# A change to a kernel

A Trainium2 kernel in raw Bass. Each change is traced through the code before it is run; then its result is given, and at the end why.

## The inputs

From the reference program:

~~~python
D_MODEL = 1024
BATCH = 1
SEQ = 512
DEPTH = 1
DEC_BATCH = 8
DEC_SEQ = 8
PAST_LEN = 4096
PAGE_SIZE = 128
D_MIX = D_MODEL
D_A = D_MIX // 2
D_B = D_MIX - D_A
GROUP_DIM = 64
N_GROUPS_A = D_A // GROUP_DIM
N_GROUPS_B = D_B // GROUP_DIM
CONV_A = 3
CONV_B = 31
IN_COLS = 3 * D_A + 2 * D_B
N_EXPERT_GROUPS = 4
EXPERTS_PER_GROUP = 8
N_EXPERTS = N_EXPERT_GROUPS * EXPERTS_PER_GROUP
TOP_K_FINE = 2
D_EXPERT = D_MODEL // 4
RMS_EPS = 1e-6
LN_EPS = 1e-5
kernel_name = "hymba_conv_hier_moe_step"
_drawn_inputs = setup_inputs
def setup_inputs(seed: int = 0) -> dict:
    key = jax.random.key(seed)
    ks = jax.random.split(key, 24)
    f32 = jnp.float32
    nrm = lambda k, shape, s: jax.random.normal(k, shape, f32) * s
    return {
        "x_prompt": nrm(ks[0], (BATCH, SEQ, D_MODEL), 1.0),
        "x_sample": nrm(ks[1], (DEC_BATCH, DEC_SEQ, D_MODEL), 1.0),
        "state_conv_a": nrm(ks[2], (DEPTH, DEC_BATCH, CONV_A - 1, D_A), 1.0),
        "state_conv_b": nrm(ks[3], (DEPTH, DEC_BATCH, CONV_B - 1, D_B), 1.0),
        "g_mix": 1.0 + nrm(ks[4], (DEPTH, D_MODEL), 0.02),
        "w_in": nrm(ks[5], (DEPTH, D_MODEL, IN_COLS), D_MODEL ** -0.5),
        "conv_a_w": nrm(ks[6], (DEPTH, CONV_A, D_A), CONV_A ** -0.5),
        "conv_b_w": nrm(ks[7], (DEPTH, CONV_B, D_B), CONV_B ** -0.5),
        "conv_b_bias": nrm(ks[8], (DEPTH, D_B), 0.02),
        "ln_g": 1.0 + nrm(ks[9], (DEPTH, D_B), 0.02),
        "ln_b": nrm(ks[10], (DEPTH, D_B), 0.02),
        "w_out": nrm(ks[11], (DEPTH, D_MIX, D_MODEL), D_MIX ** -0.5),
        "g_ffn": 1.0 + nrm(ks[12], (DEPTH, D_MODEL), 0.02),
        "w_coarse": nrm(ks[13], (DEPTH, D_MODEL, N_EXPERT_GROUPS), D_MODEL ** -0.5),
        "b_coarse": nrm(ks[14], (DEPTH, N_EXPERT_GROUPS), 0.01),
        "w_fine": nrm(ks[15], (DEPTH, N_EXPERT_GROUPS, D_MODEL, EXPERTS_PER_GROUP), D_MODEL ** -0.5),
        "b_fine": nrm(ks[16], (DEPTH, N_EXPERT_GROUPS, EXPERTS_PER_GROUP), 0.01),
        "w_gate": nrm(ks[17], (DEPTH, N_EXPERTS, D_MODEL, D_EXPERT), D_MODEL ** -0.5),
        "w_up": nrm(ks[18], (DEPTH, N_EXPERTS, D_MODEL, D_EXPERT), D_MODEL ** -0.5),
        "w_down": nrm(ks[19], (DEPTH, N_EXPERTS, D_EXPERT, D_MODEL), D_EXPERT ** -0.5),
        "g_final": 1.0 + nrm(ks[20], (D_MODEL,), 0.02),
    }
def setup_inputs(seed=0):
    import zlib
    import numpy as np
    out = dict(_drawn_inputs(seed))
    spreads = {}
    factors = {'conv_b_bias': 3.144,
     'ln_g': 8.981,
     'ln_b': 3.759,
     'b_coarse': 11.549,
     'b_fine': 13.663,
     'g_final': 25.722,
     'g_ffn': 3.09}
    for name, (base, spread) in spreads.items():
        noise = np.random.default_rng([zlib.crc32(name.encode()), seed]).standard_normal(out[name].shape)
        drawn = base * np.exp(spread * noise) if base else spread * noise
        out[name] = __import__('jax').numpy.asarray(drawn.astype(out[name].dtype))
    for name, factor in factors.items():
        out[name] = (out[name] * factor).astype(out[name].dtype)
    return out
~~~

## The kernel

This version passes the check below. Parts that the changes do not touch are left out, as marked.

~~~python
import concourse.bass as bass
from concourse import mybir
from contextlib import ExitStack
D = 1024
P = 128
KC = D // P
SEQ = 512
NS, SL = 8, 8
NTOK = SEQ + NS * SL
NT = (NTOK + P - 1) // P
TROWS = [min(P, NTOK - t * P) for t in range(NT)]
CUT = [slice(0, 2 * P), slice(2 * P, NTOK)]
LEN = [2 * P, NTOK - 2 * P]
DA = 512
CC = DA // P
KA, KB = 3, 31
HA, HB = KA - 1, KB - 1
UA = HA + SEQ + NS * (HA + SL)
UB = HB + SEQ + NS * (HB + SL)
SA, SB = HA + SEQ, HB + SEQ
WA, WB = HA + SL, HB + SL
NG, EG = 4, 8
NE = NG * EG
F = 256
T = 64
NSLOT = 6
WR = 2 * NG + NE
NEVER = -3.0e38
NPAIR = NE // 2
NBLK = NPAIR + NE + (2 * NTOK - NE * (T // 2 + 1)) // T
NIDX = NBLK + 4
PAD = 2048
QR = NS * HB // 2
# ... lines 34 to 36 left out
def build_step(nc, a, out):
# ... lines 38 to 41 left out
    AX = mybir.AxisListType
    y_prompt, y_sample, na_p, nb_p, na_s, nb_s = out
    ctx = ExitStack()
    with ctx:
        def sb(name, shape, dt=fp32):
            return ctx.enter_context(nc.sbuf_tensor(name, shape, dt))
        def sem(name):
            return ctx.enter_context(nc.semaphore(name))
# ... lines 50 to 52 left out
        PART = KC * F
        RX = sb("region_x", [P, NT * D])
        RH = sb("region_h", [P, NT * D])
        RW = sb("region_w", [P, 5 * KC * DA])
        SLOT0 = sb("slot0", [P, 3 * PART])
        ub_t = sb("ub", [P, CC * UB])
        ua_t = sb("ua", [P, CC * UA])
        z_t = sb("z", [P, KC * NTOK])
        x_in = RX[:, :].rearrange("p (t d) -> p t d", t=NT)
        hT = RH[:, 0:KC * NTOK].rearrange("p (k n) -> p k n", k=KC)
        x1 = RH[:, :].rearrange("p (t d) -> p t d", t=NT)
        SEC = KC * DA
        sec = {n: RW[:, i * SEC:(i + 1) * SEC].rearrange("p (k n) -> p k n", k=KC)
               for i, n in enumerate(["vb", "gb", "c", "va", "b"])}
        w_out_sb = RW[:, 0:2 * SEC].rearrange("p (k n) -> p k n", k=KC)
        places = [(SLOT0, 0, SLOT0, 2 * PART),
                  (RW, 2 * SEC, RW, 2 * SEC + 2 * PART), (RW, 2 * SEC + 3 * PART, RW, 2 * SEC + 5 * PART),
                  (RW, 0, RW, 2 * PART), (z_t, 0, RW, 3 * PART),
                  (RX, D, ub_t, D)]
        slot_gu = [reg[:, lo:lo + 2 * PART] for reg, lo, _, _ in places]
        slot_dn = [reg[:, lo:lo + PART] for _, _, reg, lo in places]
        ub = ub_t[:, :].rearrange("p (c n) -> p c n", c=CC)
        ua = ua_t[:, :].rearrange("p (c n) -> p c n", c=CC)
        z = z_t[:, :].rearrange("p (c n) -> p c n", c=KC)
        xn = z_t[:, 0:2 * D].rearrange("p (b d) -> p b d", b=2)
        sqj = z_t[:, 2 * D:3 * D]
        st = [RX[:, i * NTOK:(i + 1) * NTOK] for i in range(5)]
        tA = RX[:, 5 * NTOK:5 * NTOK + UA]
        tB = RX[:, 5 * NTOK + UA:5 * NTOK + 2 * UA]
        rs = RX[:, 5 * NTOK + 2 * UA:6 * NTOK + 2 * UA]
        conv_odd = rs[:, 0:SEQ]
        conv_prod = slot_dn[0][:, 0:NS * SL * KB]
        sq = ub_t[:, 0:CC * NTOK].rearrange("p (c n) -> p c n", c=CC)
# ... lines 86 to 92 stand in the diff
        sg_m = ua_t[:, 0:P]
        hid = ua_t[:, P:2 * P]
        hidT = ua_t[:, 2 * P:3 * P]
        yg = [[(SLOT0 if k == 0 else RW)[:, t * D:(t + 1) * D] for t in range(NT)] for k in range(2)]
        ident = sb("ident", [P, P])
        lnmean = sb("lnmean", [P, P])
        before = sb("before", [P, P], bf16)
        onesb = sb("onesb", [P, P], bf16)
        pst = sb("pst", [P, DA])
        prow = pst[0:KB + KA + 3, :]
        grow = sb("grow", [2 * KC, P])
        par = sb("par", [P, CC * (KB + KA + 3)])
        gains = sb("gains", [P, 2 * KC])
        gmix, gffn_k = gains[:, 0:KC], gains[:, KC:2 * KC]
        sa_rows = sb("sa_rows", [NS * HA, DA])
        sb_rows = sb("sb_rows", [P, 2 * DA])
        st_b = sb_rows
# ... lines 110 to 116 stand in the diff
        small = sb("small", [P, 64])
        lg = sb("lg", [P, NT * WR])
        RTW = 900
        rt = sb("rt", [P, RTW])
        rti = sb("rti", [P, 160], i32)
        rtu = sb("rtu", [P, 32 + 8 * NT], u32)
        maskb = sb("maskb", [P, NT * NE], bf16)
        gidx = sb("gidx", [T, NIDX], u32)
        sidx = sb("sidx", [P, NIDX], u32)
        gcol = sb("gcol", [T, 2], u32)
        scol = sb("scol", [P, 2], u32)
        bound = sb("bound", [1, NE + 4], i32)
# ... lines 129 to 135 stand in the diff
            return parv[:, c, j:j + 1]
        def wA(c, j):
            return parv[:, c, KB + j:KB + j + 1]
        ps = [ctx.enter_context(nc.psum_tensor(f"bank{i}", [P, 512], fp32)) for i in range(8)]
        s_x = [sem(f"s_xin{t}") for t in range(NT)]
        s_gmix = sem("s_gmix")
# ... lines 142 to 148 left out
        s_gfin = sem("s_gfin")
        s_const = sem("s_const")
# ... lines 151 to 177 left out
        s_zb = sem("s_zb")
        s_hist = sem("s_hist")
        s_histc = sem("s_histc")
        s_packb = sem("s_packb")
        s_packa = sem("s_packa")
        s_hout = sem("s_hout")
# ... lines 184 to 189 stand in the diff
        s_x1T = sem("s_x1T")
        s_wrg = sem("s_wrg")
        s_lg = sem("s_lg")
        s_lgc = sem("s_lgc")
        s_dve = sem("s_dve")
        s_ex = sem("s_ex")
# ... lines 196 to 198 left out
        s_place, s_placed, s_placel = sem("s_place"), sem("s_placed"), sem("s_placel")
        s_ab = sem("s_ab")
        s_inv = sem("s_inv")
        s_tab = sem("s_tab")
# ... lines 203 to 205 left out
        s_stage = sem("s_stage")
# ... lines 207 to 215 left out
        s_yc = sem("s_yc")
        s_ysc = [sem(f"s_ysc{b}") for b in range(2)]
        s_mv = sem("s_mv")
# ... lines 219 to 227 left out
        def col(n):
            at[0] += n
            return rt[:, at[0] - n:at[0]]
        iota32, iotaq, rplace = col(NE), col(NBLK), col(P)
        iota16, groupof = col(NPAIR), col(NE)
        row_f = col(2 * NT)
# ... lines 234 to 244 stand in the diff
        assert at[0] <= RTW
        ati = [0]
        def coli(n):
            ati[0] += n
# ... lines 249 to 255 stand in the diff
        ohp = ua_t[:, NT * P + 2 * NT * NE:NT * P + 3 * NT * NE].rearrange("p (i m) -> p i m", m=NPAIR)
        ohq = z_t[:, 2 * PART:2 * PART + NT * NBLK].bitcast(fp16).rearrange("p (i q) -> p i q", i=2 * NT)
        vrow, vge = [z_t[:, 2 * PART + (NT + i) * NBLK:2 * PART + (NT + i + 1) * NBLK] for i in range(2)]
        def two(v, t):
            return v[:, 2 * t:2 * t + 2]
        def ranks(t):
            bank = 6 + min(t, NT - 1) % 2
            return ps[bank][:, 64 + t * NE:64 + (t + 1) * NE]
        def place_rows(engine, t):
            for i in (2 * t, 2 * t + 1):
                ins = engine.tensor_scalar(ohr[:, i, :], rplace, rplf[:, i:i + 1], row_f[:, i:i + 1],
                                           ALU.is_equal, ALU.mult)
            return ins
        lgv = lg[:, :].rearrange("p (t n) -> p t n", t=NT)
        wrv = wr[:, :].rearrange("p (k n) -> p k n", k=KC)
        def sample(ap, start, width, lo, n):
            return ap[:, start:start + NS * width].rearrange("p (s w) -> p s w", s=NS)[:, :, lo:lo + n]
        block = ctx.enter_context(nc.Block())
        @block.sync
        def _(sp):
# ... lines 276 to 282 left out
            def load_vb(lo, hi, done):
                sp.dma_start(sec["vb"][:, lo:hi, :], w_in[:, lo:hi, cols["vb"] * DA:(cols["vb"] + 1) * DA]).then_inc(done, 16)
# ... lines 285 to 290 left out
            def load_section(n):
                sp.dma_start(sec[n], w_in[:, :, cols[n] * DA:(cols[n] + 1) * DA]).then_inc(s_w[n], 16)
# ... lines 293 to 303 left out
            for i in range(2):
                sp.dma_start(sb_rows[0:QR, i * DA:(i + 1) * DA], hb[i * QR:(i + 1) * QR, :]).then_inc(s_par, 16)
# ... lines 306 to 310 left out
            def load_part(i, part, e):
                dst = slot_dn[i] if part == 2 else slot_gu[i][:, part * PART:(part + 1) * PART]
# ... lines 313 to 319 left out
            sp.dma_start(wrv[:, :, 0:NG], a["w_coarse"][0].rearrange("(k p) g -> p k g", p=P)).then_inc(s_rp, 16)
# ... lines 321 to 323 left out
            sp.dma_start(rbias[:, 0:NG], a["b_coarse"].to_broadcast([P, NG])).then_inc(s_rp, 16)
            sp.dma_start(rbias[:, 2 * NG:WR],
                         a["b_fine"].rearrange("l g e -> l (g e)").to_broadcast([P, NE])).then_inc(s_rp, 16)
# ... lines 327 to 329 left out
            for t in range(NT):
                sp.dma_start(x1[0:TROWS[t], t, :], rows_of(t)).then_inc(s_xr, 16)
# ... lines 332 to 341 left out
            sp.wait_ge(s_h2, NT)
# ... lines 343 to 345 left out
            for i in range(2):
                sp.wait_ge(s_h2d[i], 16 * ((NT + 1 - i) // 2))
# ... lines 348 to 350 left out
            sp.wait_ge(s_tab, 1)
            def reload(it, i):
                last = sp.value_load(bound[0:1, bass.ds(it * NSLOT + (i + 1 - NSLOT), 1)],
                                     min_val=1, max_val=NBLK)
                for part in range(3):
                    if part == 0:
                        sp.wait_ge(s_gu, last)
                    if part == 2:
                        sp.wait_ge(s_down, last)
# ... lines 360 to 373 left out
            for t in range(NT):
                dst = y_prompt[0, t * P:(t + 1) * P, :] if t < NT - 1 else y_sample.rearrange("s l d -> (s l) d")
                sp.wait_ge(s_norm[t], 1)
                sp.dma_start(dst, x1[0:TROWS[t], t, :]).then_inc(s_out, 16)
            sp.wait_ge(s_hout, 16 * 5)
            sp.wait_ge(s_out, 16 * NT)
        @block.scalar
        def _(act):
            def rms(at, n, t, squared, done):
                act.wait_ge(squared, t + 1)
                nc.scalar.activation(small[0:n, at + 24 + t:at + 25 + t], small[0:n, at + t:at + t + 1], ACT.Sqrt,
                                     scale=1.0 / D, bias=eps_rms[0:n, :]).then_inc(done, 1)
# ... lines 386 to 389 left out
            for t in range(NT):
# ... lines 391 to 394 left out
                nc.scalar.activation(sqj[0:n, :], x_in[0:n, t, :], ACT.Square,
                                     accum_out=small[0:n, t:t + 1]).then_inc(s_sq1, 1)
# ... lines 397 to 408 left out
            def states():
                act.wait_ge(s_const, NCON)
# ... lines 411 to 419 left out
                ins.then_inc(s_hist, 1)
# ... lines 421 to 430 left out
            for c in range(CC):
# ... lines 432 to 435 left out
                if c == 1:
                    act.wait_ge(s_hist, 3)
                    nc.scalar.activation(st_p[0:HB, :], ps[6][0:HB, :], ACT.Copy)
                    nc.scalar.activation(st_b[0:QR, 0:DA], ps[7][0:QR, :], ACT.Copy).then_inc(s_histc, 1)
# ... lines 440 to 446 left out
                if c == 1:
                    act.wait_ge(s_hist, 4)
                    nc.scalar.activation(st_b[0:QR, DA:2 * DA], ps[6][0:QR, :], ACT.Copy).then_inc(s_histc, 1)
# ... lines 450 to 453 left out
            for j in range(2):
                for k in range(CC):
                    act.wait_ge(s_zn, j * CC + k + 1)
                    nc.scalar.activation(z[:, CC + k, CUT[j]], z[:, CC + k, CUT[j]], ACT.Silu,
                                         scale=parv[:, k, KB + KA + 1:KB + KA + 2],
                                         bias=parv[:, k, KB + KA + 2:KB + KA + 3]).then_inc(s_zb, 1)
            act.wait_ge(s_var, 1)
            act.dma_start(gffn, a["g_ffn"].to_broadcast([P, D])).then_inc(s_gf, 16)
            for t in range(NT):
                n = TROWS[t]
                act.wait_ge(s_x1, 2 * t + 2)
                if t >= 2:
                    act.wait_ge(s_h2d[t % 2], 16 * (t // 2))
                nc.scalar.activation(h2[0:n, t % 2, :], x1[0:n, t, :], ACT.Square,
                                     accum_out=small[0:n, 8 + t:9 + t]).then_inc(s_sq2, 1)
                rms(8, n, t, s_sq2, s_rms2)
                if t:
                    act.wait_ge(s_lg, t)
                for j in range(2):
                    act.wait_ge(s_x1t, 2 * t + j + 1)
# ... lines 474 to 489 stand in the diff
            act.wait_ge(s_tab, 1)
            pairs = act.value_load(bound[0:1, PAIRS:PAIRS + 1], min_val=NPAIR // 2, max_val=NBLK // 2)
            odd = act.value_load(bound[0:1, ODD:ODD + 1], min_val=0, max_val=1)
            def tokens_out(n):
                act.wait_ge(s_xt_ps, n)
                nc.scalar.activation(xT[:, :, :].rearrange("p k n -> p (k n)"), ps[0][:, :], ACT.Copy).then_inc(s_xt, 1)
            def block_of(q, b):
# ... lines 497 to 502 left out
                nc.scalar.activation(yblk[b], ps[3][:, :], ACT.Copy).then_inc(s_yc, 1)
# ... lines 504 to 511 left out
            nc.scalar.activation(small[:, 62:63], eps_rms, ACT.Sqrt)
            for t in range(NT):
                n = TROWS[t]
                if t in BY_PE:
                    i = BY_PE.index(t)
                    act.wait_ge(s_comb, i + 1)
                    nc.scalar.activation(yg[0][t][:, 512:D], ps[5 + 2 * i][:, :], ACT.Square,
                                         accum_out=small[:, 8 + t:9 + t]).then_inc(s_sqhalf, 1)
                    nc.scalar.activation(yg[0][t][:, 0:512], ps[4 + 2 * i][:, :], ACT.Square,
                                         accum_out=small[:, 16 + t:17 + t]).then_inc(s_sq3, 1)
                    act.wait_ge(s_sq3, t + 1)
                    act.wait_ge(s_eps3, i + 1)
                    nc.scalar.activation(small[:, 40 + t:41 + t], small[:, 16 + t:17 + t], ACT.Sqrt,
                                         scale=1.0 / D, bias=small[:, 48 + t:49 + t]).then_inc(s_rms3, 1)
                    continue
                act.wait_ge(s_fin, t - sum(p < t for p in BY_PE) + 1)
                nc.scalar.activation(yg[0][t][0:n, :], x1[0:n, t, :], ACT.Square,
                                     accum_out=small[0:n, 16 + t:17 + t]).then_inc(s_sq3, 1)
                rms(16, n, t, s_sq3, s_rms3)
        @block.gpsimd
        def _(pool):
# ... lines 533 to 537 left out
                               base=0, pattern=[[-1, P]], channel_multiplier=1).then_inc(s_ident, 1)
            pool.memset(before[:, :], 1.0).then_inc(s_const0, 1)
            pool.memset(lnmean[:, :], 1.0 / DA).then_inc(s_const, 1)
            for c in range(CC):
                pool.memset(ub[:, c, 0:HB], 0.0).then_inc(s_const, 1)
                pool.memset(ua[:, c, 0:HA], 0.0).then_inc(s_const, 1)
            pool.memset(lg[:, :], 0.0).then_inc(s_const, 1)
# ... lines 545 to 553 stand in the diff
            H = T // 4
            halves = rplace.rearrange("p (k h a b) -> p k h a b", k=2, h=2, a=H)
            rows_lower, rows_upper = halves[:, :, 0, :, :], halves[:, :, 1, :, :]
# ... lines 557 to 563 stand in the diff
                          allow_small_or_imprecise_dtypes=True).then_inc(s_const, 1)
            pool.wait_ge(s_const0, 2)
            pool.affine_select(out=before[:, :], in_=before[:, :], compare_op=ALU.is_gt, fill=0.0,
                               base=0, pattern=[[1, P]], channel_multiplier=-1).then_inc(s_const, 1)
            pool.wait_ge(s_hist, 1)
            for c in range(CC):
                pool.wait_ge(s_evac, 2 * c + 2)
                sv = st[0]
                sg = st[1]
                pool.tensor_tensor(ub[:, c, HB:HB + SEQ], sv[:, 0:SEQ], sg[:, 0:SEQ], ALU.mult)
                pool.tensor_tensor(sample(ub[:, c, :], SB, WB, HB, SL),
                                   sv[:, SEQ:NTOK].rearrange("p (s l) -> p s l", s=NS),
                                   sg[:, SEQ:NTOK].rearrange("p (s l) -> p s l", s=NS), ALU.mult).then_inc(s_ub, 1)
                pool.wait_ge(s_ub, c + 1)
                pool.tensor_copy(hist_b[:, c, :].rearrange("p (s j) -> p s j", s=NS),
                                 sample(ub[:, c, :], SB, WB, SL, HB)).then_inc(s_packb, 1)
            pool.wait_ge(s_rp, 16 * (NG + 3))
            pool.tensor_tensor(wrv, wrv, gffn_k.unsqueeze(2).to_broadcast([P, KC, WR]), ALU.mult).then_inc(s_wrg, 1)
            n3 = UA - HA
            for c in range(CC):
                pool.wait_ge(s_evac, 2 * CC + 3 * c + 2)
                pool.tensor_tensor(ua[:, c, HA:HA + SEQ], st[2][:, 0:SEQ], st[3][:, 0:SEQ], ALU.mult)
                pool.tensor_tensor(sample(ua[:, c, :], SA, WA, HA, SL),
                                   st[2][:, SEQ:NTOK].rearrange("p (s l) -> p s l", s=NS),
                                   st[3][:, SEQ:NTOK].rearrange("p (s l) -> p s l", s=NS), ALU.mult).then_inc(s_ua, 1)
                pool.wait_ge(s_ua, c + 1)
                pool.tensor_copy(hist_a[:, c, :].rearrange("p (s j) -> p s j", s=NS),
                                 sample(ua[:, c, :], SA, WA, SL, HA)).then_inc(s_packa, 1)
# ... lines 592 to 594 left out
                pool.tensor_scalar(tA[:, 0:n3], ua[:, c, 0:n3], wA(c, 0), None, ALU.mult).then_inc(s_pa, 1)
                pool.tensor_scalar(tB[:, 0:n3], ua[:, c, 1:1 + n3], wA(c, 1), None, ALU.mult).then_inc(s_pa, 1)
                pool.wait_ge(s_pa, base + 2)
                pool.tensor_tensor(tA[:, 0:n3], tA[:, 0:n3], tB[:, 0:n3], ALU.add).then_inc(s_pa, 1)
                pool.wait_ge(s_pa, base + 3)
                pool.tensor_scalar(tB[:, 0:n3], ua[:, c, 2:2 + n3], wA(c, 2), None, ALU.mult).then_inc(s_pa, 1)
                pool.wait_ge(s_pa, base + 4)
                pool.tensor_tensor(tA[:, 0:n3], tA[:, 0:n3], tB[:, 0:n3], ALU.add).then_inc(s_pa, 1)
                pool.wait_ge(s_pa, base + 5)
                pool.wait_ge(s_evac, 2 * CC + 3 * c + 3)
                pool.tensor_tensor(z[:, c, 0:SEQ], tA[:, 0:SEQ], st[4][:, 0:SEQ], ALU.mult)
# ... lines 606 to 620 stand in the diff
                                        bounds_check=NTOK - 1, oob_is_err=False).then_inc(s_gath[b], 16)
            for b in range(2):
                fetch(b, gidx[:, b:b + 1])
            pairs = pool.value_load(bound[0:1, PAIRS:PAIRS + 1], min_val=NPAIR // 2, max_val=NBLK // 2)
            odd = pool.value_load(bound[0:1, ODD:ODD + 1], min_val=0, max_val=1)
            def gather(g, b):
                pool.tensor_copy(gcol[:, b:b + 1], gidx[:, bass.ds(g, 1)]).then_inc(s_gi, 1)
                pool.wait_ge(s_gi, g - 1)
                pool.tensor_tensor(carry[:, 0:1], carry[:, 1:2], carry[:, 1:2], ALU.add)
                fetch(b, gcol[:, b:b + 1])
            def scatter(g, b, count):
                pool.wait_ge(s_yc, count)
                pool.tensor_copy(scol[:, b:b + 1], sidx[:, bass.ds(g, 1)]).then_inc(s_si, 1)
                pool.wait_ge(s_si, count)
                pool.tensor_tensor(carry[:, 2:3], carry[:, 1:2], carry[:, 1:2], ALU.add)
# ... lines 636 to 639 left out
            for g in range(2, 4):
                pool.wait_ge(s_mv, g - 1)
                gather(g, g % 2)
            with pool.Fori(0, pairs - 1) as h:
                for b in range(2):
                    pool.wait_ge(s_mv, h * 2 + (b + 3))
# ... lines 646 to 656 left out
        def _(dve):
            done = [0]
            def link(ins):
                done[0] += 1
                ins.then_inc(s_dve, 1)
                dve.wait_ge(s_dve, done[0])
            dve.wait_ge(s_const, NCON)
# ... lines 664 to 666 left out
            def rstd(at, n, t):
                c = small[0:n, at + 24 + t:at + 25 + t]
                link(nc.vector.reciprocal(c, c))
            def gain_in(t):
                n = TROWS[t]
                dve.wait_ge(s_xT, t + 1)
                for j in range(2):
                    ins = nc.vector.tensor_tensor(hT[:, 4 * j:4 * j + 4, t * P:t * P + n],
# ... lines 675 to 677 left out
            def norm_in(t):
                n = TROWS[t]
                dve.wait_ge(s_rms1, t + 1)
                if t >= XN_DVE:
                    c = small[0:n, 24 + t:25 + t]
                    nc.vector.reciprocal(c, c).then_inc(s_rstd1, 1)
# ... lines 684 to 687 left out
                nc.vector.tensor_scalar(xn[0:n, t % 2, :], x_in[0:n, t, :], small[0:n, 24 + t:25 + t], None,
                                        ALU.mult).then_inc(s_xn, 1)
# ... lines 690 to 701 left out
            dve.wait_ge(s_hist, 1)
# ... lines 703 to 707 left out
            for c in range(CC):
# ... lines 709 to 721 left out
                last = [even, odd]
                for j in range(2, KB):
                    dve.wait_ge(s_conv, last[j % 2])
# ... lines 725 to 729 left out
                    if j == 4:
                        dve.wait_ge(s_conv, summed)
                        conv(nc.vector.tensor_scalar(zs, zs, bias, None, ALU.add))
                dve.wait_ge(s_conv, last[1])
                dve.wait_ge(s_conv, last[0])
                joined = conv(nc.vector.tensor_tensor(zc, zc, conv_odd, ALU.add))
            dve.wait_ge(s_conv, done_conv[0])
            dve.wait_ge(s_hist, 2)
            def add_chunks(v, ready):
                for k in (0, 2):
                    ready(k + 2)
                    ins = nc.vector.tensor_tensor(sq[:, k, :], v(k), v(k + 1), ALU.add)
                link(ins)
                return nc.vector.tensor_tensor(sq[:, 0, :], sq[:, 0, :], sq[:, 2, :], ALU.add)
            add_chunks(lambda k: z[:, CC + k, :], lambda k: None).then_inc(s_cb, 1)
            dve.wait_ge(s_mu, 1)
            for k in range(CC):
                for j in range(2):
                    zz = z[:, CC + k, CUT[j]]
                    ins = nc.vector.tensor_tensor(zz, zz, ps[6 + j][:, 0:LEN[j]], ALU.subtract)
                ins.then_inc(s_dev, 1)
            add_chunks(lambda k: sq[:, k, :], lambda k: dve.wait_ge(s_sqb, k)).then_inc(s_sqs, 1)
            for j in range(2):
                dve.wait_ge(s_lnsd, j + 1)
                link(nc.vector.reciprocal(rs[:, CUT[j]], rs[:, CUT[j]]))
                for k in range(CC):
                    nc.vector.tensor_tensor(z[:, CC + k, CUT[j]], z[:, CC + k, CUT[j]], rs[:, CUT[j]], ALU.mult).then_inc(s_zn, 1)
            dve.wait_ge(s_xr, 16 * NT)
            dve.wait_ge(s_rp, 16 * (NG + 3))
# ... lines 759 to 764 stand in the diff
            def select(t):
                dve.wait_ge(s_lgc, t + 1)
                v = v8[:, 8 * t:8 * t + 8]
                vi = rtu[:, 32 + 8 * t:40 + 8 * t]
                coarse = lgv[:, t, 0:2 * NG]
                link(nc.vector.max(v, coarse))
                nc.vector.tensor_scalar(e4[:, NG * t:NG * t + NG], lgv[:, t, 0:NG], v[:, 0:1], None, ALU.subtract)
                link(nc.vector.max_index(vi, v, coarse))
                link(nc.vector.tensor_tensor(barred, groupof, vi[:, 0:1].to_broadcast([P, NE]), ALU.not_equal))
                link(nc.vector.scalar_tensor_tensor(out=masked, in0=barred, scalar=NEVER, in1=lgv[:, t, 2 * NG:WR],
                                                    op0=ALU.mult, op1=ALU.add))
                link(nc.vector.max(v, masked))
                nc.vector.tensor_tensor(dlt[:, t:t + 1], v[:, 1:2], v[:, 0:1], ALU.subtract)
                link(nc.vector.max_index(vi, v, masked))
                oh = ohe[:, 2 * t:2 * t + 2, :]
                link(nc.vector.tensor_tensor(oh, iota32.unsqueeze(1).to_broadcast([P, 2, NE]),
                                             vi[:, 0:2].unsqueeze(2).to_broadcast([P, 2, NE]), ALU.is_equal))
                nc.vector.tensor_tensor(maskb[:, t * NE:(t + 1) * NE], oh[:, 0, :], oh[:, 1, :], ALU.add).then_inc(s_mask, 1)
                nc.vector.tensor_scalar(two(pairu, t), vi[:, 0:2], 1, None, ALU.logical_shift_right)
                link(nc.vector.tensor_scalar(two(pari, t), vi[:, 0:2], 1, None, ALU.bitwise_and))
                nc.vector.tensor_scalar(two(low32, t), two(pari, t), -float(T // 2), float(T // 2), ALU.mult, ALU.add)
                nc.vector.tensor_scalar(two(sgn, t), two(pari, t), 2.0, -1.0, ALU.mult, ALU.add)
                nc.vector.tensor_tensor(ohp[:, 2 * t:2 * t + 2, :], iota16.unsqueeze(1).to_broadcast([P, 2, NPAIR]),
                                        two(pairu, t).unsqueeze(2).to_broadcast([P, 2, NPAIR]), ALU.is_equal)
# ... lines 789 to 797 left out
            def split(t, k=1):
                nc.vector.tensor_scalar(some(qrel, t, k), some(ranki, t, k), T.bit_length() - 1, None, ALU.arith_shift_right)
                return nc.vector.tensor_scalar(some(rpl, t, k), some(ranki, t, k), T - 1, None, ALU.bitwise_and)
            def shifted(t, k=1):
                return nc.vector.tensor_scalar(some(ranki, t, k), some(rankf, t, k), float(T // 2), None, ALU.add)
            def halve(t, k=1):
                nc.vector.tensor_tensor(some(sgnq, t, k), some(qrel, t, k), some(sgn, t, k), ALU.mult)
                return nc.vector.scalar_tensor_tensor(out=some(lower, t, k), in0=some(qrel, t, k), scalar=0.0,
                                                      in1=some(low32, t, k), op0=ALU.is_equal, op1=ALU.mult)
            def placed(t, k=1):
                return nc.vector.tensor_tensor(some(rplf, t, k), some(rpl, t, k), some(lower, t, k), ALU.subtract)
            def place(t):
# ... lines 810 to 812 left out
                link(rank_of(t))
                link(shifted(t))
                link(split(t))
                link(halve(t))
                placed(t).then_inc(s_place, 1)
            for t in range(NT):
# ... lines 819 to 822 left out
                for j in range(2):
                    xh = x1[0:n, t, j * 512:(j + 1) * 512]
                    lo = 0 if n > T else j * T
                    nc.vector.tensor_tensor(xh, xh, ps[2 * (t % 2) + j][lo:lo + n, :], ALU.add).then_inc(s_x1, 1)
                if t == 0:
                    dve.wait_ge(s_hist, 5)
                    nc.vector.tensor_copy(st_p[64:64 + HA, :], ps[6][0:HA, :]).then_inc(s_histc, 1)
                    dve.wait_ge(s_hist, 6)
                    nc.vector.tensor_copy(st_p[32:32 + NS * HA, :], ps[7][0:NS * HA, :]).then_inc(s_histc, 1)
                else:
# ... lines 833 to 878 stand in the diff
            nc.vector.tensor_scalar(bound[0:1, LASTP:LASTP + 1], pairi[0:1, :], -1, None, ALU.add)
# ... lines 880 to 889 stand in the diff
            link(nc.vector.tensor_tensor(pgr, pgr, ngm, ALU.mult))
            link(nc.vector.reciprocal(w12[:, 0:NT], pgr))
            link(nc.vector.tensor_tensor(w12[:, NT:2 * NT], w12[:, 0:NT], dlt, ALU.mult))
            dve.wait_ge(s_tab, 1)
            pairs = dve.value_load(bound[0:1, PAIRS:PAIRS + 1], min_val=NPAIR // 2, max_val=NBLK // 2)
            odd = dve.value_load(bound[0:1, ODD:ODD + 1], min_val=0, max_val=1)
            def move(q, b):
# ... lines 897 to 915 stand in the diff
                    block_of(q, b)
                    move(q + 1, b)
            with nc.vector.If(odd > 0):
                block_of(pairs, 0)
            dve.wait_ge(s_gfin, 16)
            def add_rows(t, done):
                n = TROWS[t]
                for k in range(2):
# ... lines 924 to 926 left out
                    nc.vector.scalar_tensor_tensor(out=x1[0:n, t, :], in0=yg[k][t][0:n, :],
                                                   scalar=w12[0:n, k * NT + t:k * NT + t + 1],
                                                   in1=x1[0:n, t, :], op0=ALU.mult, op1=ALU.add)\
                        .then_inc(s_fin if k else s_fin1, 1)
            def normed(t):
                n = TROWS[t]
                c = small[0:n, 40 + t:41 + t]
                dve.wait_ge(s_rms3, t + 1)
                nc.vector.reciprocal(c, c).then_inc(s_rstd3, 1)
                dve.wait_ge(s_rstd3, t + 1)
                if t in BY_PE:
                    i = BY_PE.index(t)
                    for j in range(2):
                        ins = nc.vector.scalar_tensor_tensor(out=x1[:, t, j * 512:(j + 1) * 512], in0=ps[4 + 2 * i + j][:, :],
                                                             scalar=c, in1=gfin[:, j * 512:(j + 1) * 512],
                                                             op0=ALU.mult, op1=ALU.mult)
                else:
                    ins = nc.vector.scalar_tensor_tensor(out=x1[0:n, t, :], in0=x1[0:n, t, :], scalar=c, in1=gfin[0:n, :],
# ... lines 945 to 954 left out
        def _(pe):
# ... lines 956 to 958 left out
            def keep_busy(n, bank=5):
                for _ in range(n):
                    mm(ps[bank][:, :], onesb[:, :], ident[:, :].bitcast(bf16)[:, 0:2 * P].unsqueeze(1)
                       .to_broadcast([P, 2, 2 * P]), start=True, stop=True)
# ... lines 963 to 1024 left out
            def rows_out(bank, n, src):
                for c in range(CC):
                    ins = tr(ps[bank][0:n, c * P:(c + 1) * P], src(c), ident[:, :])
                ins.then_inc(s_hist, 1)
            for c in range(CC):
                for i, name in enumerate(("c", "va", "b")):
                    if c == 0:
# ... lines 1032 to 1034 left out
                        else:
                            pe.wait_ge(s_hist, 1)
# ... lines 1037 to 1043 left out
                    if (c, i) == (1, 2):
                        pe.wait_ge(s_histc, 1)
                        rows_out(6, QR, lambda c: hist_b[:, c, QR:2 * QR])
                    if (c, i) == (3, 0):
                        pe.wait_ge(s_histc, 2)
# ... lines 1049 to 1086 left out
            def logits(t):
# ... lines 1088 to 1091 left out
                else:
                    pe.wait_ge(s_histc, 4)
# ... lines 1094 to 1109 left out
            for t in range(NT):
                if t >= 2:
                    pe.wait_ge(s_x1, 2 * t - 2)
                if TROWS[t] > T:
# ... lines 1114 to 1119 left out
                else:
                    for k in range(KC):
# ... lines 1122 to 1125 left out
                        for j in range(2):
                            ins = mm(ps[2 * (t % 2) + j][j * T:j * T + TROWS[t], :], z[:, k, t * P:NTOK],
                                     w_out_sb[:, k, j * 512:(j + 1) * 512], start=(k == 0), stop=(k == KC - 1))
                    ins.then_inc(s_o, 1)
                if t == 0:
                    pe.wait_ge(s_packa, CC)
                    rows_out(6, HA, lambda c: ua[:, c, SEQ:SEQ + HA])
                    rows_out(7, NS * HA, lambda c: hist_a[:, c, :])
                else:
                    logits(t - 1)
            x1_transpose(NT - 1)
# ... lines 1137 to 1149 stand in the diff
            wdn = [w.rearrange("p (c d) -> p c d", c=F // P) for w in slot_dn]
            H = T // 2
            def tokens(k0, k1):
                for k in range(k0, k1):
                    ins = tr(ps[0][:, k * T:(k + 1) * T], xrow[:, k * P:(k + 1) * P], ident[0:T, 0:T])
                return ins
            def block_of(g, halves, turn):
                pe.wait_ge(s_xt, g + 1)
                for k in range(KC):
                    for h in range(2):
                        if halves[0] == halves[1]:
                            ins = mm(ps[1][h * T:(h + 1) * T, 0:2 * P].rearrange("p (w f) -> p w f", w=2), xT[:, k, :],
                                     wgu[halves[0]][:, :, k, h, :], start=(k == 0), stop=(k == KC - 1))
                            continue
                        for half, i in enumerate(halves):
                            r0 = h * T + half * H
# ... lines 1166 to 1169 left out
                pe.wait_ge(s_mv, g + 2)
# ... lines 1171 to 1176 left out
                pe.wait_ge(s_yc, g + 1)
                for i in sorted(set(halves)):
                    pe.wait_ge(s_wexp[i][2], turn * 16 + 16)
                for c in range(F // P):
                    for quarter in range(4):
                        r0, h = quarter % 2 * H, quarter // 2
                        ins = mm(ps[3][quarter * H:(quarter + 1) * H, :], hidT[:, c * T + r0:c * T + r0 + H],
# ... lines 1184 to 1190 stand in the diff
            def pair(it, i):
                e = it * NSLOT + i
                first = pe.value_load(bound[0:1, bass.ds(e, 1)], min_val=0, max_val=NBLK - 1)
                after = pe.value_load(bound[0:1, bass.ds(e + 1, 1)], min_val=1, max_val=NBLK)
                end = pe.value_load(bound[0:1, bass.ds(e + 2, 1)], min_val=1, max_val=NBLK)
                for part in range(2):
# ... lines 1197 to 1206 left out
            with pe.Fori(0, NE // NSLOT) as it:
                for i in range(0, NSLOT, 2):
                    pair(it, i)
            for i in range(0, NE % NSLOT, 2):
                pair(NE // NSLOT, i)
            pe.wait_ge(s_diag, 2 * len(BY_PE))
            for i, t in enumerate(BY_PE):
                for j in range(2):
                    mm(ps[4 + 2 * i + j][:, :], ident[:, :], x1[:, t, j * 512:(j + 1) * 512], start=True, stop=False)
            keep_busy(18, 1)
# ... lines 1217 to 1243 left out
~~~

## The check

Each version is built for the chip and then run in the instruction-level simulator with its race detector on. The run must end, and the outputs must be finite and agree with the reference within bounds. A version can fail by a data race, a semaphore race, a deadlock, NaN or inf, wrong values, a read of memory that it has not written, or a refusal by the build. The simulator fills memory that was never written with NaN and refuses most reads of bytes that still belong to an earlier tile.

## Change 1, to the kernel above

~~~diff
--- before.py
+++ after.py
@@ -86,7 +86,6 @@
         x1T = RX[:, 0:D].rearrange("p (k n) -> p k n", k=KC)
         h2 = RX[:, D:3 * D].rearrange("p (b d) -> p b d", b=2)
         gffn = ub_t[:, 0:D]
-        gfin = ub_t[:, 0:D]
         stage = [RX[0:T, 0:D], RX[T:P, 0:D]]
         xT = z_t[:, 2 * PART:2 * PART + KC * T].rearrange("p (k n) -> p k n", k=KC)
         yblk = [ua_t[:, 3 * P + b * D // 2:3 * P + (b + 1) * D // 2] for b in range(2)]
@@ -110,7 +109,9 @@
         xrow = sb_rows[0:T, :]
         st_p = pst
         diag = [[pst[:, (2 * i + k) * P:(2 * i + k + 1) * P] for k in range(2)] for i in range(len(BY_PE))]
-        hist_b = sb("hist_b", [P, CC * NS * HB])[:, :].rearrange("p (c n) -> p c n", c=CC)
+        hist_t = sb("hist_b", [P, D])
+        hist_b = hist_t[:, 0:CC * NS * HB].rearrange("p (c n) -> p c n", c=CC)
+        gfin = hist_t[:, :]
         hist_a = sb("hist_a", [P, CC * NS * HA])[:, :].rearrange("p (c n) -> p c n", c=CC)
         wr = sb("wr", [P, KC * WR])
         rbias = sb("rbias", [P, WR])
@@ -129,7 +130,7 @@
         PAIRS, ODD, LASTP = NE + 1, NE + 2, NE + 3
         eps_rms, eps_ln = small[:, 60:61], small[:, 61:62]
         carry = sb("carry", [P, 4])[:, :]
-        NCON = 20 + 2 * CC
+        NCON = 19 + 2 * CC
         NP = KB + KA + 3
         parv = par[:, :].rearrange("p (c n) -> p c n", c=CC)
         def wB(c, j):
@@ -184,6 +185,7 @@
         s_o = sem("s_o")
         s_x1 = sem("s_x1")
         s_sq2 = sem("s_sq2")
+        s_rstd2 = sem("s_rstd2")
         s_h2 = sem("s_h2")
         s_h2d = [sem(f"s_h2d{i}") for i in range(2)]
         s_x1t = sem("s_x1t")
@@ -234,11 +236,11 @@
         halfp = col(1)
         pgr, ngm, w12 = col(NT), col(NT), col(2 * NT)
         sbase = col(NE)
-        pfx = [col(16 + NE), col(16 + NE)]
+        ends = col(NE)
         pick2 = col(4 * NE)
         v8 = col(8 * NT)
         e4, barred, masked, dlt = col(NG * NT), col(NE), col(NE), col(NT)
-        mark = col(2)
+        evens = col(NE)
         low32, sgn, sgnq, lower = col(2 * NT), col(2 * NT), col(2 * NT), col(2 * NT)
         rankf, rplf = col(2 * NT), col(2 * NT)
         blkf = col(2 * NT)
@@ -249,7 +251,7 @@
             return rti[:, ati[0] - n:ati[0]]
         ranki, rpl, qrel = coli(2 * NT), coli(2 * NT), coli(2 * NT)
         pari, pairu = rtu[:, 0:2 * NT], rtu[:, 2 * NT:4 * NT]
-        counti, nbi = coli(NE), coli(16 + NE)
+        counti, nbi = coli(NE), coli(NE)
         nblki, pairi, parti, rowi = coli(1), coli(1), coli(1), coli(2 * NT)
         ohr = ua_t[:, 0:NT * P].bitcast(fp16).rearrange("p (i r) -> p i r", i=2 * NT)
         ohe = ua_t[:, NT * P:NT * P + 2 * NT * NE].rearrange("p (i e) -> p i e", e=NE)
@@ -474,16 +476,20 @@
                     nc.scalar.activation(x1T[:, 4 * j:4 * j + 4, 0:n],
                                          ps[4 + j][:, 0:4 * n].rearrange("p (k n) -> p k n", k=4), ACT.Copy)\
                       .then_inc(s_x1T, 1)
+                act.wait_ge(s_rstd2, t + 1)
+                nc.scalar.activation(h2[0:n, t % 2, :], x1[0:n, t, :], ACT.Copy, scale=small[0:n, 32 + t:33 + t]).then_inc(s_h2, 1)
                 act.wait_ge(s_h2, t + 1)
                 act.dma_start(h2_dram[t * P:t * P + n, :], h2[0:n, t % 2, :]).then_inc(s_h2d[t % 2], 16)
-            act.wait_ge(s_histc, 4)
-            act.dma_start(gfin, a["g_final"].rearrange("(l d) -> l d", l=1).to_broadcast([P, D])).then_inc(s_gfin, 16)
-            act.dma_start(nb_p[0, 0], st_p[0:HB, :]).then_inc(s_hout, 16)
-            act.dma_start(na_s[0].rearrange("s j c -> (s j) c"), st_p[32:32 + NS * HA, :]).then_inc(s_hout, 16)
-            act.dma_start(na_p[0, 0], st_p[64:64 + HA, :]).then_inc(s_hout, 16)
-            nbs = nb_s[0].rearrange("s j c -> (s j) c")
-            for i in range(2):
-                act.dma_start(nbs[i * QR:(i + 1) * QR, :], st_b[0:QR, i * DA:(i + 1) * DA]).then_inc(s_hout, 16)
+                if t == 2:
+                    act.wait_ge(s_histc, 4)
+                    act.wait_ge(s_hist, 6)
+                    act.dma_start(gfin, a["g_final"].rearrange("(l d) -> l d", l=1).to_broadcast([P, D])).then_inc(s_gfin, 16)
+                    act.dma_start(nb_p[0, 0], st_p[0:HB, :]).then_inc(s_hout, 16)
+                    act.dma_start(na_s[0].rearrange("s j c -> (s j) c"), st_p[32:32 + NS * HA, :]).then_inc(s_hout, 16)
+                    act.dma_start(na_p[0, 0], st_p[64:64 + HA, :]).then_inc(s_hout, 16)
+                    nbs = nb_s[0].rearrange("s j c -> (s j) c")
+                    for i in range(2):
+                        act.dma_start(nbs[i * QR:(i + 1) * QR, :], st_b[0:QR, i * DA:(i + 1) * DA]).then_inc(s_hout, 16)
             act.wait_ge(s_mask, NT)
             nc.scalar.activation(e4, e4, ACT.Exp).then_inc(s_ex, 1)
             nc.scalar.activation(dlt, dlt, ACT.Exp).then_inc(s_ex, 1)
@@ -545,9 +551,6 @@
             pool.memset(rbias[:, NG:2 * NG], NEVER).then_inc(s_const, 1)
             pool.memset(wrv[:, :, NG:2 * NG], 0.0).then_inc(s_const, 1)
             pool.memset(carry, 0.0).then_inc(s_const, 1)
-            pool.memset(nbi[:, 0:16], 0).then_inc(s_const, 1)
-            for v in pfx:
-                pool.memset(v[:, 0:16], 0.0).then_inc(s_const, 1)
             pool.memset(bound[0:1, 0:1], 0).then_inc(s_const, 1)
             pool.memset(gidx[:, NBLK:NIDX], PAD).then_inc(s_const, 1)
             pool.memset(eps_ln, LN_EPS).then_inc(s_const, 1)
@@ -557,7 +560,7 @@
             for v, pat, base, mul in ((iota32, [[1, NE]], 0, 0), (iotaq, [[1, NBLK]], 1, 0),
                                       (rows_lower, [[0, 2], [1, H], [H, 2]], 0, 0),
                                       (rows_upper, [[0, 2], [-1, H], [H, 2]], T - 1 - H, 0), (iota16, [[1, NPAIR]], 0, 0),
-                                      (groupof, [[1, NG], [0, EG]], 0, 0),
+                                      (groupof, [[1, NG], [0, EG]], 0, 0), (evens, [[0, NPAIR], [-1, 2]], 1, 0),
                                       (parti, [[1, 1]], 0, 1),
                                       (rowi, [[-P, NT], [-NTOK, 2]], PAD, -1)):
                 pool.iota(v, pattern=pat, base=base, channel_multiplier=mul,
@@ -606,15 +609,15 @@
                 pool.tensor_tensor(z[:, c, SEQ:NTOK].rearrange("p (s l) -> p s l", s=NS),
                                    tA[:, SA:SA + NS * WA].rearrange("p (s w) -> p s w", s=NS)[:, :, 0:SL],
                                    st[4][:, SEQ:NTOK].rearrange("p (s l) -> p s l", s=NS), ALU.mult).then_inc(s_za, 1)
-            for t in range(NT - 2):
+            for t in range(NT - 1):
                 pool.wait_ge(s_place, t + 1)
                 place_rows(pool, t).then_inc(s_placed, 1)
             pool.wait_ge(s_ab, 1)
             pool.memset(RX[:, 0:D], 0.0).then_inc(s_stage, 1)
-            pool.wait_ge(s_tab, 1)
-            pool.wait_ge(s_stage, 1)
             for i in range(2):
                 pool.wait_ge(s_h2d[i], 16 * ((NT + 1 - i) // 2))
+            pool.wait_ge(s_stage, 1)
+            pool.wait_ge(s_tab, 1)
             def fetch(b, rows):
                 pool.indirect_dma_start(stage[b], None, h2_dram[:, :],
                                         bass.IndirectOffsetOnAxis(ap=rows, axis=0),
@@ -759,6 +762,7 @@
             dve.wait_ge(s_gf, 16)
             def logits(t):
                 n = TROWS[t]
+                dve.wait_ge(s_rstd2, t + 1)
                 dve.wait_ge(s_lg, t + 1)
                 nc.vector.scalar_tensor_tensor(out=lgv[0:n, t, :], in0=ps[6 + t % 2][0:n, 0:WR], scalar=small[0:n, 32 + t:33 + t],
                                                in1=rbias[0:n, :], op0=ALU.mult, op1=ALU.add).then_inc(s_lgc, 1)
@@ -833,46 +837,31 @@
                     logits(t - 1)
                     select(t - 1)
                 dve.wait_ge(s_rms2, t + 1)
-                rstd(8, n, t)
-                if t >= 2:
-                    dve.wait_ge(s_h2d[t % 2], 16 * (t // 2))
-                nc.vector.scalar_tensor_tensor(out=h2[0:n, t % 2, :], in0=x1[0:n, t, :], scalar=small[0:n, 32 + t:33 + t],
-                                               in1=gffn[0:n, :], op0=ALU.mult, op1=ALU.mult).then_inc(s_h2, 1)
+                c = small[0:n, 32 + t:33 + t]
+                nc.vector.reciprocal(c, c).then_inc(s_rstd2, 1)
             logits(NT - 1)
             select(NT - 1)
             dve.wait_ge(s_rank, NT)
             nc.vector.tensor_scalar(counti, ranks(NT), float(T // 2 - 1), float(T - 1), ALU.add, ALU.max)
             rank_sum(NT - 2)
             link(rank_sum(NT - 1, 1))
-            nc.vector.tensor_scalar(nbi[:, 16:16 + NE], counti, T.bit_length() - 1, None, ALU.arith_shift_right)
+            nc.vector.tensor_scalar(nbi, counti, T.bit_length() - 1, None, ALU.arith_shift_right)
             link(rank_of(NT - 2, 2))
-            sums = [nbi, pfx[0], pfx[1], pfx[0], pfx[1], pfx[0]]
-            for i, sh in enumerate((1, 2, 4, 8, 16)):
-                src, dst = sums[i], sums[i + 1]
-                if i == 0:
-                    nc.vector.scalar_tensor_tensor(out=dst[:, 16:16 + NE], in0=src[:, 16:16 + NE], scalar=1.0,
-                                                   in1=src[:, 15:15 + NE], op0=ALU.add, op1=ALU.add)
-                    ins = shifted(NT - 2, 2)
-                else:
-                    ins = nc.vector.tensor_tensor(dst[:, 16:16 + NE], src[:, 16:16 + NE], src[:, 16 - sh:16 - sh + NE], ALU.add)
-                if i == 1:
-                    ins = split(NT - 2, 2)
-                elif i == 2:
-                    ins = halve(NT - 2, 2)
-                elif i == 3:
-                    ins = placed(NT - 2, 2)
-                link(ins)
-            last = sums[-1][:, 16:16 + NE]
-            shared = last.rearrange("p (m s) -> p m s", s=2)[:, :, 0]
-            link(nc.vector.tensor_tensor(ohp, ohp, shared.unsqueeze(1).to_broadcast([P, 2 * NT, NPAIR]), ALU.mult))
-            nc.vector.tensor_copy(nblki[0:1, :], last[0:1, NE - 1:NE])
-            link(nc.vector.tensor_reduce(blkf, ohp, AX.X, ALU.add))
-            nc.vector.tensor_copy(bound[0:1, 1:NE + 1], last[0:1, :])
+            nc.vector.tensor_tensor_scan(ends, evens, nbi, 0.0, ALU.add, ALU.add)
+            link(shifted(NT - 2, 2))
+            shared = ends.rearrange("p (m s) -> p m s", s=2)[:, :, 0]
+            nc.vector.tensor_tensor(ohp, ohp, shared.unsqueeze(1).to_broadcast([P, 2 * NT, NPAIR]), ALU.mult)
+            link(split(NT - 2, 2))
+            nc.vector.tensor_reduce(blkf, ohp, AX.X, ALU.add)
+            link(halve(NT - 2, 2))
+            placed(NT - 2, 2).then_inc(s_place, 1)
             link(nc.vector.tensor_tensor(blkf, blkf, sgnq, ALU.add))
             nc.vector.tensor_tensor(ohq, iotaq.unsqueeze(1).to_broadcast([P, 2 * NT, NBLK]),
                                     blkf.unsqueeze(2).to_broadcast([P, 2 * NT, NBLK]), ALU.is_equal).then_inc(s_ab, 1)
-            for t in (NT - 2, NT - 1):
-                place_rows(nc.vector, t).then_inc(s_placel, 1)
+            dve.wait_ge(s_place, NT - 1)
+            place_rows(nc.vector, NT - 1).then_inc(s_placel, 1)
+            link(nc.vector.tensor_copy(nblki[0:1, :], ends[0:1, NE - 1:NE]))
+            nc.vector.tensor_copy(bound[0:1, 1:NE + 1], ends[0:1, :])
             nc.vector.tensor_scalar(bound[0:1, PAIRS:PAIRS + 1], nblki[0:1, :], 1, None, ALU.arith_shift_right)
             nc.vector.tensor_scalar(bound[0:1, ODD:ODD + 1], nblki[0:1, :], 1, None, ALU.bitwise_and)
             link(nc.vector.tensor_scalar(pairi[0:1, :], nblki[0:1, :], 1, None, ALU.arith_shift_right))
@@ -880,10 +869,8 @@
             dve.wait_ge(s_inv, 1)
             nc.vector.tensor_scalar(vge[0:T, :], ps[0][0:T, 0:NBLK], float(PAD - NTOK), -float(NTOK), ALU.is_le, ALU.mult)
             link(nc.vector.tensor_scalar(vrow, ps[0][:, 0:NBLK], -1.0, float(PAD), ALU.mult, ALU.add))
-            nc.vector.tensor_scalar(sidx[:, 0:NBLK], vrow, 2.0, halfp, ALU.mult, ALU.add)
-            link(nc.vector.tensor_tensor(gidx[:, 0:NBLK], vrow[0:T, :], vge[0:T, :], ALU.add))
-            nc.vector.memset(mark[:, 0:1], 1.0).then_inc(s_yc, 1)
-            nc.vector.memset(mark[:, 1:2], 1.0).then_inc(s_tab, 1)
+            nc.vector.tensor_tensor(gidx[:, 0:NBLK], vrow[0:T, :], vge[0:T, :], ALU.add).then_inc(s_tab, 1)
+            nc.vector.tensor_scalar(sidx[:, 0:NBLK], vrow, 2.0, halfp, ALU.mult, ALU.add).then_inc(s_yc, 1)
             dve.wait_ge(s_ex, 2)
             link(nc.vector.tensor_reduce(pgr, e4.rearrange("p (t g) -> p t g", g=NG), AX.X, ALU.add))
             link(nc.vector.tensor_scalar(ngm, dlt, 1.0, None, ALU.add))
@@ -897,19 +884,20 @@
                 dve.wait_ge(s_gath[b], q * 16 + 16)
                 if not isinstance(q, int) or b:
                     dve.wait_ge(s_xt_ps, q * 2 + b)
-                nc.vector.tensor_copy(xrow.rearrange("r (k p) -> r k p", k=KC),
-                                      stage[b].rearrange("r (p k) -> r k p", k=KC)).then_inc(s_mv, 1)
+                nc.vector.tensor_tensor(xrow.rearrange("r (k p) -> r k p", k=KC), stage[b].rearrange("r (p k) -> r k p", k=KC),
+                                        gffn[b * T:(b + 1) * T, :].rearrange("r (p k) -> r k p", k=KC), ALU.mult)\
+                    .then_inc(s_mv, 1)
             def block_of(q, b):
                 dve.wait_ge(s_silu, q * 2 + (b + 1))
                 nc.vector.tensor_tensor(hid, sg_m, ps[1][:, P:2 * P], ALU.mult).then_inc(s_hid, 1)
                 dve.wait_ge(s_hT_ps, q * 2 + (b + 1))
                 nc.vector.tensor_copy(hidT, ps[2][:, 0:P]).then_inc(s_hidT, 1)
             dve.wait_ge(s_hout, 16 * 5)
+            move(0, 0)
             for i, t in enumerate(BY_PE):
                 for k in range(2):
                     nc.vector.tensor_scalar(diag[i][k], ident[:, :], w12[:, k * NT + t:k * NT + t + 1], None,
                                             ALU.mult).then_inc(s_diag, 1)
-            move(0, 0)
             move(0, 1)
             with nc.vector.Fori(0, pairs) as q:
                 for b in range(2):
@@ -1137,13 +1125,15 @@
             logits(NT - 1)
             rank(NT - 2)
             rank(NT - 1)
-            keep_busy(10)
+            keep_busy(6)
             pe.wait_ge(s_placed, NT - 2)
             pe.wait_ge(s_ab, 1)
             for i in range(2 * NT):
                 n = TROWS[i // 2]
-                if i in (2 * (NT - 2), 2 * (NT - 1)):
-                    pe.wait_ge(s_placel, i // 2 - (NT - 3))
+                if i == 2 * (NT - 2):
+                    pe.wait_ge(s_placed, NT - 1)
+                if i == 2 * (NT - 1):
+                    pe.wait_ge(s_placel, 1)
                 ins = mm(ps[0][:, 0:NBLK], ohr[0:n, i, :], ohq[0:n, i, :], start=(i == 0), stop=(i == 2 * NT - 1))
             ins.then_inc(s_inv, 1)
             wgu = [w.rearrange("p (w k f h) -> p w k h f", w=2, k=KC, h=2) for w in slot_gu]
@@ -1184,7 +1174,7 @@
                                  wdn[halves[quarter % 2]][:, c, h * 512:(h + 1) * 512],
                                  start=(c == 0), stop=(c == F // P - 1))
                 ins.then_inc(s_down, 1)
-            keep_busy(18)
+            keep_busy(24)
             pe.wait_ge(s_tab, 1)
             pe.wait_ge(s_mv, 1)
             tokens(0, KC).then_inc(s_xt_ps, 1)
~~~

### Trace

1. Hunks in order.
- `gfin` leaves `ub_t[:, 0:D]`. `hist_b` becomes a view of a new `[P, D]` tensor `hist_t`, and `gfin` covers all of it.
- `NCON` goes from `20 + 2 * CC` to `19 + 2 * CC`.
- Semaphore `s_rstd2` is added.
- In `rt`, `pfx` (2 x 48) and `mark` (2) go; `ends` (32) and `evens` (32) come. `nbi` shrinks to NE.
- Scalar engine: writes `h2` by a Copy with scale `small[32+t]`, incrementing `s_h2`; the history DMAs and the `gfin` load move to t == 2.
- Pool: three memsets with `s_const` go, one iota (`evens`) comes. Pool places NT-1 tiles; the waits before the first fetch are reordered.
- Vector: `logits` waits `s_rstd2`; reciprocal replaces `rstd` plus the `h2` product. A scan replaces the five-step prefix; `s_place` gets a fourth increment; `s_tab` and `s_yc` move onto the `gidx` and `sidx` writes. `move` multiplies by `gffn`, and `move(0, 0)` moves up.
- PE: placement waits and `keep_busy` counts change.

2. `hist_t`/`gfin`. `hist_b` held 4*8*30 = 960 words; now 1024, so 256 bytes more per partition, which is small. Does the `gfin` load overwrite `hist_b` before PE has read it? The scalar engine first runs `act.wait_ge(s_histc, 4)` and `act.wait_ge(s_hist, 6)`. `s_hist` is incremented by each `rows_out`, and vector uses 5 and 6 for the two at t == 0, so 6 covers every transpose that reads `hist_b`. Pool's pack writes precede those reads. Order holds.

3. `NCON`. The vector block starts with `dve.wait_ge(s_const, NCON)`, and the scalar engine's `states()` waits for the same number. So the number of increments must reach it. Counting the printed increments on `s_const` before the change:
- `lnmean` memset: 1.
- `ub` and `ua` memsets: 2*CC = 8.
- `lg`: 1.
- `rbias`, `wrv`, `carry`: 3.
- `nbi`: 1, and the loop over `pfx`: 2.
- `bound`, `gidx`, `eps_ln`: 3.
- iotas `iota32, iotaq, rows_lower, rows_upper, iota16, groupof, parti, rowi`: 8.
- affine_select of `before`: 1.
Sum: 1+1+3+1+2+3+8+1 = 20, plus 8 = 28. The old `NCON` is 20 + 8 = 28. The count and the constant agree exactly.

4. Same count after. Removed: `nbi` 1 and the loop `for v in pfx`, which runs twice, 2; so 3 gone. Added: the iota `evens`, 1. Sum: 1+1+3+3+9+1 = 18, plus 8 = 26. The new `NCON` is 19 + 8 = 27. Printed increments stop at 26, one below what the wait needs. The reduction by one fits a loop counted as a single memset.

5. Could another increment supply the 27th? Lines 533 to 537, ahead of the `ident` select, are left out and might hold an `s_const` increment. The old count of 20 is met exactly by the printed ones, and the old code waits for it as "all constants written". A hidden increment would have made the old wait one short of the last constant; the exact match speaks against it. `s_const0` and `s_ident` are separate semaphores. So the printed lines give a wait that is never met: vector stops at its first wait, and everything behind it (`s_xn`, `s_hist`, ...) stalls. That ends in a hang.

6. Remaining places: the scan. `ends[e] = evens[e] + ends[e-1] + nbi[e]` from 0.0. With `evens` = 1,0,1,0..., the extra is 1,1,2,2,...,16,16. The old chain gave `nbi[e]+nbi[e-1]+1` summed at steps of 2, with the same extra floor(e/2)+1. Values agree. Both inputs start at partition 0 in SBUF. `nbi` is int32 beside fp32, and the Trainium skill says integer operands are converted and exact below 2^24. `nbi` is settled by `link(rank_of(NT - 2, 2))`.

7. Chain after the scan. `link(shifted)` completes after `ends`, then `ohp` is multiplied; `link(split)` stands before the reduce of `ohp`; `link(halve)` before `placed` and before `blkf + sgnq`. Each reader follows a wait on a later instruction of vector's FIFO queue. `ends` to `nblki` and `bound` comes far later. `ohq` reads `blkf` after its link.

8. Placement counts, NT = 5. The code of `place` increments `s_place` once a call; tiles 0..2 give 3, and `placed(NT - 2, 2)` gives 4. Pool's range is 4 and waits 1..4. Vector waits `s_place >= 4` before `place_rows(nc.vector, 4)`, which `placed` with k=2 has filled. PE waits `s_placed` 3, then 4 at i == 6, and `s_placel` 1 at i == 8. Counts fit, and the two writers fill different `ohr` columns.

9. `h2` and gains. The Copy on the scalar engine reads `small[32+t]` after `s_rstd2 >= t + 1`; its buffer was freed by the `s_h2d` wait above the Square, and the Square itself was waited on through `s_sq2` in `rms`. `s_h2` still totals 5. The dropped gain returns in `move`, where `stage[b]` and `gffn[b * T:(b + 1) * T, :]` start at the same partition (0 or 64), so the two SBUF inputs share a quadrant. `gffn` stays in `ub_t[:, 0:D]`, below slot 5's `ub_t` at D, now that `gfin` has gone elsewhere. Its arrival was waited for by `dve.wait_ge(s_gf, 16)`.

10. Table semaphores. `s_tab` now rides on the `gidx` write; the `bound` writes stand ahead of it in the same FIFO queue. `sidx` gets `s_yc`, one increment as the old memset had, and scatter waits on `s_yc`. Pool's fetch follows `s_tab`, `s_stage` and both `s_h2d` waits. `rt` falls by 34 words, under 900.

11. Weighing. The rest of the change traces clean; the start-up count does not. 26 increments against a wait for 27 is met first, on every schedule, at vector's first wait. The one doubt is an unprinted increment in lines 533 to 537. The forecast is a deadlock.

Verdict before the run: it deadlocks (chance of passing: 10 in 100).

### Result

The version deadlocked.

~~~text
DeadlockException: Deadlock detected!
simulate(): machine quiescent with 40 timeline(s) still parked — deadlock:
  core 0 I-1743: parked on SemWait { wait: SyncWait { sync_type: semaphore, id: 127, ant_name: Some("s_xn"), wait_mode: sem_ge_imm, wait_value: Some(1), wait_reg: None }, receive_overhead_ns: 29 }
  core 0 I-382: parked on SemWait { wa
~~~

## Trying a fix

Steps 4 and 5 found it: printed `s_const` increments total 26, while `NCON` asks 27. Vector stops at `dve.wait_ge(s_const, NCON)`, so `s_xn` never reaches the 1 that I-1743 awaits; I-382's line is cut. `NCON` must lose two, because the deleted `pfx` loop supplied two increments.

~~~diff
--- before.py
+++ after.py
@@ -131,5 +131,5 @@
         eps_rms, eps_ln = small[:, 60:61], small[:, 61:62]
         carry = sb("carry", [P, 4])[:, :]
-        NCON = 19 + 2 * CC
+        NCON = 18 + 2 * CC
         NP = KB + KA + 3
         parv = par[:, :].rearrange("p (c n) -> p c n", c=CC)
~~~

With `NCON` at 18 + 8 = 26, the wait equals the printed increments, so it passes only once every counted constant is written, `evens` included. The patch adds no storage or instruction. The remaining risk is an uncounted `s_const` increment in a left-out line, or a fault further on that the early stop hid, for instance around the scan or the placement counts. Both were checked against the printed order, so passing is likely. Chance of passing: 88 in 100.

The patched version passed the check.

The two runs together bear out the count of 26: with the wait at 27 the kernel deadlocked, and with 26 it passes, though the patched version was not run on a chip. The patch cures the fault and gives up nothing, since the wait still covers all printed constants. "`NCON` must lose two" holds against the old 28, but the `pfx` loop alone is not the reason: with `nbi` three increments go, and with `evens` one comes. Against the failing 27 it loses one. The change's other hunks passed together; none was tested alone.

## Why change 1 failed

The deciding rule comes from the code: a `wait_ge` passes only once the increments of its semaphore add up to its value. Before the change the printed increments and `NCON` were both 28, so the wait was met and covered every printed constant.

A chip would hang too; the Trainium skill's page on debugging hangs lists unsatisfiable semaphore waits as a cause.

The trace in hindsight. Steps 3 and 4 decided it; recounted, both hold. Step 5 rested on left-out lines 533 to 537, using the old exact match. The result bears out its reading: the patched version differs only in `NCON = 18 + 2 * CC` and passes with that line alone changed.

To carry over. When a change removes or adds increments of a semaphore, recount every increment, loop passes included, against the value that its waits use. Here a loop over two buffers counted for two.
